# A change to a kernel

A Trainium2 kernel in raw Bass. Each change is traced through the code before it is run; then its result is given, and at the end why.

## The inputs

From the reference program:

~~~python
D_MODEL = 1024
BATCH = 1
SEQ = 512
DEPTH = 1
ROPE_THETA = 10000.0
NORM_EPS = 1e-6
GN_EPS = 1e-5
RET_HEADS = 4
RET_DK = 64
RET_DV = 128
RET_CHUNK = 128
NSA_HEADS = 8
NSA_KV_HEADS = 2
NSA_DK = 64
NSA_GROUP = NSA_HEADS // NSA_KV_HEADS
CMP_BLOCK = 32
CMP_STRIDE = 16
CMP_HID = 256
SLC_BLOCK = 64
SLC_TOPK = 16
SLC_LOCAL = 2
WINDOW = 512
NSA_QBLOCK = 128
SEL_BIG = 1e9
NEG = -1e30
D_RET = RET_HEADS * RET_DV
D_NSA = NSA_HEADS * NSA_DK
D_MIX = D_RET + D_NSA
RET_QK = RET_HEADS * RET_DK
NSA_KV = NSA_KV_HEADS * NSA_DK
NSA_GATES = 3 * NSA_HEADS
SPLITS = [RET_QK, RET_QK, D_RET, D_RET, D_NSA] + [NSA_KV] * 6 + [NSA_GATES]
IN_COLS = sum(SPLITS)
D_FF = 2816
CONV_WIDTH = 3
MIX_WIDTH = D_MODEL
HGRN_WIDTH = MIX_WIDTH // 2
CONV_WIDTH_2 = MIX_WIDTH - HGRN_WIDTH
HGRN_HEAD_DIM = 128
HGRN_HEADS = HGRN_WIDTH // HGRN_HEAD_DIM
CONV_GROUPS = 4
CONV_GROUP_DIM = CONV_WIDTH_2 // CONV_GROUPS
CONV_TAPS = 3
CHUNK = 64
IN_COLS_2 = 4 * HGRN_WIDTH + 3 * CONV_WIDTH_2
def setup_inputs(seed=0):
    out = dict(first_inputs(seed))
    for name, value in second_inputs(seed + 1).items():
        if name != "x":
            out[name + "_2"] = value
    return out
def setup_inputs(seed=0):
    import zlib
    import numpy as np
    out = dict(_drawn_inputs(seed))
    spreads = {}
    factors = {'ret_gn_w': 2.928,
     'cmp_k_pos': 44.85,
     'cmp_v_pos': 4.394,
     'norm_ffn_post': 3.514,
     'norm1_w_2': 6.204,
     'hgrn_onorm_w_2': 25.125,
     'conv_onorm_w_2': 64.0,
     'norm2_w_2': 22.139,
     'final_norm_w_2': 7.759}
    for name, (base, spread) in spreads.items():
        noise = np.random.default_rng([zlib.crc32(name.encode()), seed]).standard_normal(out[name].shape)
        drawn = base * np.exp(spread * noise) if base else spread * noise
        out[name] = __import__('jax').numpy.asarray(drawn.astype(out[name].dtype))
    for name, factor in factors.items():
        out[name] = (out[name] * factor).astype(out[name].dtype)
    return out
~~~

## The kernel

This version passes the check below. Parts that the changes do not touch are left out, as marked.

~~~python
from contextlib import ExitStack
import numpy as np
import concourse.bass as bass
from concourse import mybir
F32 = mybir.dt.float32
F32R = mybir.dt.float32r
U32 = mybir.dt.uint32
I32 = mybir.dt.int32
ACT = mybir.ActivationFunctionType
ALU = mybir.AluOpType
AX = mybir.AxisListType.X
P = 128
D = 1024
S = 512
NT = S // P
# ... lines 16 to 24 left out
DK = 64
# ... lines 26 to 30 left out
GROUP = 8
NGRP = P // GROUP
PH, PK, TOPK = 8, 128, 16
PHASES = [("win", 24), ("cmp", 8), ("ada", 6 * NK), ("wout", 8), ("up", 2 * NF), ("down", NF),
          ("win2", 28), ("wout2", 8), ("query", 16), ("experts", 2 * P)]
FIRST = {}
# ... lines 37 to 41 left out
def constants():
# ... lines 43 to 64 left out
    cols["iota"] = np.tile(i.astype(f), (P, 1))
# ... lines 66 to 86 left out
def build(nc, d):
    const_at, n_const = offsets(CONST_COLS)
    param_at, n_param = offsets(PARAM_COLS)
    with ExitStack() as ctx:
# ... lines 91 to 94 left out
        def over(parent, name, first, cols, dt):
            return nc.alloc_sbuf_tensor_at(name, [P, cols], dt, offset=(place[parent] + 31) // 32 * 32 + 4 * first)[:, :]
        sems = {}
        def sem(name):
            if name not in sems:
                sems[name] = ctx.enter_context(nc.semaphore(name))
            return sems[name]
        CON, PAR = sb("CON", n_const), sb("PAR", n_param)
        X = sb("X", NT * D)[:, :].rearrange("p (t n) -> p t n", t=NT)
# ... lines 104 to 113 left out
        A = sb("A", 22528)
        PS = ctx.enter_context(nc.psum_tensor("PS", [P, 8, 512], F32))
        def con(name):
            o, w = const_at[name]
            return CON[:, o:o + w]
        def par(name, a=0, b=None):
            o, w = param_at[name]
            return PAR[:, o + a:o + (w if b is None else b)]
        used_misc = [0]
        def misc(n):
            used_misc[0] += n
            assert used_misc[0] <= 1024
            return MISC[:, used_misc[0] - n:used_misc[0]]
        ident = con("ident")
        sumsq, rstd = misc(4), misc(4)
        def wait(eng, s, v):
            if not (isinstance(v, int) and v <= 0):
                eng.wait_ge(sem(s), v)
        phase = {"pe": 0, "act": 0, "dve": 0}
        def barrier(eng, who):
            phase[who] += 1
            eng.drain().then_inc(sem("phase_ended"), 1)
            eng.wait_ge(sem("phase_ended"), 3 * phase[who])
        def link_for(eng, name):
            count = [0]
            def link(ins):
# ... lines 140 to 145 stand in the diff
        def plus(c, n):
            return (c[0] + n, c[1], c[2])
        def number(c, n=0):
            return c[0] + n + c[2] * c[1] if not isinstance(c[1], int) else c[0] + n
# ... lines 150 to 153 left out
        def split_high(act, c, w=CW):
# ... lines 155 to 157 left out
            wait(act, "chunk_used", number(c, 1 - RING))
            nc.scalar.activation(WHr[:, slot(c), 0:w], RAW[:, slot(c), 0:w], ACT.Copy).then_inc(sem("high_done"), 1)
        def split_low(dve, c, w=CW):
# ... lines 161 to 163 left out
            nc.vector.tensor_tensor(WLr[:, slot(c), 0:w], RAW[:, slot(c), 0:w], WH[:, slot(c), 0:w],
                                    ALU.subtract).then_inc(sem("low_done"), 1)
        def mm3(out, L, R, first, last):
            nc.tensor.matmul(out, L[0], R[0], start=first, stop=False)
            nc.tensor.matmul(out, L[0], R[1], start=False, stop=False)
            return nc.tensor.matmul(out, L[1], R[0], start=False, stop=last)
        def mm_t(pe, c, out, rhs=None, n=S):
# ... lines 171 to 173 left out
            for k in range(NK):
                r = (HHr[:, k, :], HLr[:, k, :]) if rhs is None else rhs(k)
                last = mm3(out, (wh[:, k, :], wl[:, k, :]), r, k == 0, k == NK - 1)
            last.then_inc(sem("chunk_used"), 1)
        def mm_n2(pe, c, q, bank, w=512):
# ... lines 179 to 181 left out
            for kk in range(2):
                k = 2 * q + kk
                for t in range(NT):
                    ts = slice(t * P, (t + 1) * P)
# ... lines 186 to 188 left out
        def mm_n1(pe, c, L, first, final):
            pe.wait_ge(sem("low_done"), number(c, 1))
            for t in range(NT):
                ts = slice(t * P, (t + 1) * P)
                for h in range(2):
                    hs = slice(h * 512, (h + 1) * 512)
# ... lines 195 to 198 left out
        JUNK = A[:, 4096:5120]
        TMP = A[:, 5120:6144].rearrange("p (r n) -> p r n", r=2)
# ... lines 201 to 203 left out
        def rms_act(act, link, src, tag, n=NT):
            for t in range(n):
                ins = nc.scalar.activation(JUNK if len(src(t).shape) == 2 else JUNK.rearrange("p (a b) -> p a b", a=2),
# ... lines 207 to 209 left out
            ins.then_inc(sem("rms_squares"), 1)
            act.wait_ge(sem("rms_mean"), NORMS.index(tag) + 1)
            nc.scalar.activation(rstd, rstd, ACT.Sqrt).then_inc(sem("rms_root"), 1)
        def rms_dve(dve, link, tag):
            dve.wait_ge(sem("rms_squares"), NORMS.index(tag) + 1)
            nc.vector.tensor_scalar(rstd, sumsq, 1.0 / D, EPS, ALU.mult, ALU.add).then_inc(sem("rms_mean"), 1)
# ... lines 216 to 224 left out
        def turn_dve(dve, link, tag, scale, bias=None, ready=None):
            for k in range(NK):
                n = NK * TURNS.index(tag) + k
                dve.wait_ge(sem("tile_turned"), n + 1)
                wait(dve, "tile_high", n - 1)
                sc = scale(k)
                if sc is None:
                    ins = nc.vector.tensor_copy(TMP[:, k % 2, :], PS[:, k, :])
                elif bias is None:
                    ins = nc.vector.tensor_scalar(TMP[:, k % 2, :], PS[:, k, :], sc, None, ALU.mult)
                else:
                    ins = nc.vector.tensor_scalar(TMP[:, k % 2, :], PS[:, k, :], sc, bias(k), ALU.mult, ALU.add)
                ins.then_inc(sem("tile_scaled"), 1)
                dve.wait_ge(sem("tile_high"), n + 1)
                link(nc.vector.tensor_tensor(HLr[:, k, :], TMP[:, k % 2, :], HH[:, k, :], ALU.subtract))
        def turn_act(act, tag):
            for k in range(NK):
                act.wait_ge(sem("tile_scaled"), NK * TURNS.index(tag) + k + 1)
                nc.scalar.activation(HHr[:, k, :], TMP[:, k % 2, :], ACT.Copy).then_inc(sem("tile_high"), 1)
        def norm_turn(eng, who, tag, link=None, scale=None, bias=None):
# ... lines 245 to 255 left out
            barrier(eng, who)
        def banks(t):
            return PS[:, 2 * t:2 * t + 2, :]
        def add_normed(eng, who, tag, link=None):
            barrier(eng, who)
            if who == "act":
                rms_act(eng, link, banks, tag)
            elif who == "dve":
# ... lines 264 to 267 left out
                eng.wait_ge(sem("row_landed"), 16 * {"mixpost": 1, "ffpost": 2}[tag])
# ... lines 269 to 271 left out
            barrier(eng, who)
        PJ = A[:, 0:NT * IN_COLS].rearrange("p (t n) -> p t n", t=NT)
# ... lines 274 to 288 left out
        def rope_dve(link):
            for t in range(NT):
                for o, n in ((RQ, 8), (NQ, 8), (KSL, 2), (KWN, 2)):
                    src = PJ[:, t, o:o + n * DK].rearrange("p (h x) -> p h x", x=DK)
# ... lines 293 to 318 left out
        CT = PJ[:, 0, RQ:RQ + 512], PJ[:, 1, RQ:RQ + 512]
        E4 = R1[:, 0:1024].rearrange("p (t h n) -> p t h n", t=NT, h=NH)
        PTC = R1[:, 1024:2048].rearrange("p (u t) -> p u t", u=8)
        mx4, z4 = misc(32), misc(32)
        gates = misc(NT * 24).rearrange("p (t g h) -> p t g h", t=NT, g=3)
# ... lines 324 to 326 left out
        nmax, zsum = misc(64), misc(64)
# ... lines 328 to 333 left out
        CA = misc(8)
        CABr = over("HH", "CAB", 2048, 2048, F32R).rearrange("p (s k n) -> p s k n", s=2, k=NK)
        CAB = CABr.bitcast(F32)
        MOD = misc(32)
# ... lines 338 to 345 left out
        HQ, HF, HG, HV, CB, CC, CX = (reg(n) for n in range(7))
        HK, SC8, SC9 = reg(7), reg(8), reg(9)
        RST = A[:, 20992:22528]
        LEVEL = RST[:, 0:1024].bitcast(U32).rearrange("p (n t) -> p n t", n=8)
        STATE = RST.rearrange("p (c h n) -> p c h n", c=3, h=4)
        lb, oml, lbt = misc(4), misc(4), misc(12)
        eb = misc(16)
# ... lines 353 to 355 left out
        XF = X.rearrange("p t n -> p (t n)")
        TV = XF[:, 0:1024].rearrange("p (t f k) -> p t f k", t=NT, f=16)
        TIU = XF[:, 1024:2048].rearrange("p (t f k) -> p t f k", t=NT, f=16)
        BV = XF[:, 2048:2304].rearrange("p (r h k) -> p r h k", r=2, h=PH)
        BI = XF[:, 2304:2432].rearrange("p (h k) -> p h k", h=PH)
# ... lines 361 to 371 stand in the diff
        OHB = A[:, 18432:20480].rearrange("p (r n) -> p r n", r=16)
        WGTr = over("A", "WGT", 0, 16384, F32R).rearrange("p (b s i t) -> p b s i t", b=2, s=2, i=GROUP)
        WGT = WGTr.bitcast(F32)
# ... lines 375 to 381 left out
        def experts(eng, step):
            cx = FIRST["experts"]
            step((cx, 0, 0), 0, 0, True, False)
            with eng.Fori(0, (NGRP - 2) // 2) as i:
# ... lines 386 to 393 left out
        def _(sp):
            def load(c, src, w=CW):
                v = number(c, 1 - RING)
                wait(sp, "low_done", v)
                dst = RAW[:, slot(c), 0:w]
                if len(src.shape) == 3:
                    dst = dst.rearrange("p (a b) -> p a b", a=src.shape[1])
                sp.dma_start(dst, src).then_inc(sem(f"raw_landed{slot(c)}"), 16)
# ... lines 402 to 409 left out
            def looped(name, n, src, per=4):
                c0 = FIRST[name]
                with sp.Fori(0, n // per) as i:
                    for j in range(per):
                        load((c0 + j, i, per), src(i * per + j))
            c0 = FIRST["ada"]
            ada = dr["w_ada"].rearrange("(k p) (v n) -> v k p n", p=P, v=6)
            with sp.Fori(0, 6) as i:
# ... lines 418 to 446 left out
        def _(pool):
# ... lines 448 to 461 left out
            pool.wait_ge(sem("phase_ended"), 3 * 14)
            pool.dma_start(ROW[:, :], dr["final_w"].partition_broadcast(P)).then_inc(sem("row_landed"), 16)
            pool.dma_start(RST[:, 0:1024], dr["levels"].bitcast(F32)).then_inc(sem("levels_landed"), 16)
# ... lines 465 to 494 stand in the diff
            pool.wait_ge(sem("out_ready"), NT)
            pool.dma_start(dr["out"].rearrange("(t p) n -> p t n", p=P), X).then_inc(sem("out_landed"), 16)
            pool.wait_ge(sem("out_landed"), 16)
# ... lines 498 to 500 left out
        def _(act):
# ... lines 502 to 508 left out
            for b in range(6):
# ... lines 510 to 514 left out
                for t in range(NT):
                    last = nc.scalar.activation(PJ[:, t, b * 512:b * 512 + w], PS[:, 4 * (b % 2) + t, 0:w], ACT.Copy)
# ... lines 517 to 521 left out
            for n in range(20):
                act.wait_ge(sem("head_turned"), n + 1)
                dst = RT[0:64, n, :] if n < 8 else QT[0:64, n - 8, :] if n < 16 else KT[0:64, n - 16, :]
                nc.scalar.activation(dst, PS[0:64, n % 8, :], ACT.Copy,
# ... lines 526 to 530 left out
            for w in range(2):
                act.wait_ge(sem("cmp_turned"), w + 1)
                for g in range(2):
                    last = nc.scalar.activation(CT[g], PS[:, g, :], ACT.Copy)
                last.then_inc(sem("cmp_stored"), 1)
                act.wait_ge(sem("blk_ready"), w + 1)
                nc.scalar.activation(BLHr, BLK, ACT.Copy).then_inc(sem("blk_high"), 1)
# ... lines 538 to 540 left out
                for f in range(2):
                    for g in range(2):
                        src = PS[:, 2 + f, 32 * g:32 * g + 32]
# ... lines 544 to 556 left out
            nc.scalar.activation(E4, E4, ACT.Exp).then_inc(sem("cmp_exp"), 1)
# ... lines 558 to 562 left out
            for s in range(len(units) + 1):
                if s < len(units):
# ... lines 565 to 567 left out
                    wait(act, "at_turned", s - 1)
# ... lines 569 to 571 left out
                if u >= 0 and u % 2 == 0:
                    w = (units[u][1] + 1) * P
                    act.wait_ge(sem("at_turned"), u + 1)
                    wait(act, "at_pv", u - 1)
                    nc.scalar.activation(PT[:, u % 2, 0:w], PS[:, 2 + u % 2, 0:w], ACT.Copy).then_inc(sem("at_stored0"), 1)
# ... lines 577 to 579 left out
                elif v in (0, 1, 3, 4) and k == NK:
                    act.wait_ge(sem("chunk_used"), FIRST["ada"] + NK * (v + 1))
                    wait(act, "mod_taken", v)
# ... lines 583 to 605 left out
            for k in range(NF):
                if k == 0:
                    for m in range(3):
                        nc.scalar.activation(GSHr[:, m, :], GT[:, m, :], ACT.Copy).then_inc(sem("gt_high"), 1)
# ... lines 610 to 617 left out
            nc.scalar.activation(lbt[:, 4:12], lbt[:, 4:12], ACT.Exp).then_inc(sem("lb_exp"), 1)
            norm_turn(act, "act", "pre3", link)
            c0 = FIRST["win2"]
            for m in range(24):
# ... lines 622 to 624 left out
                src = PS[:, m % 4, :]
                if kind == 0:
                    ins = nc.scalar.activation(HQ[:, n, :], src, ACT.Copy)
                elif kind == 1:
                    nc.scalar.activation(HF[:, n, :], src, ACT.Sigmoid)
                    ins = nc.scalar.activation(HK[:, n, :], src, ACT.Sigmoid, scale=-1.0)
                elif kind == 2:
                    ins = nc.scalar.activation(HG[:, n, :], src, ACT.Silu)
                else:
                    ins = nc.scalar.activation((CB, CC, CX)[kind - 3][:, n, :], src, ACT.Copy)
                ins.then_inc(sem("p2_stored"), 1)
# ... lines 636 to 638 left out
            for t in range(NT):
                nc.scalar.activation(HV[:, t, :], PS[:, 4 + t, :], ACT.Copy)
# ... lines 641 to 648 left out
            for n, m in enumerate(LEVELS):
                act.wait_ge(sem("lv_diff"), n + 1)
                e = flat(CC).rearrange("p (b s m) -> p b s m", s=2, m=m)
                nc.scalar.activation(e[:, :, 0, :], e[:, :, 0, :], ACT.Exp, scale=-1.0)
                nc.scalar.activation(e[:, :, 1, :], e[:, :, 1, :], ACT.Exp).then_inc(sem("lv_exp"), 1)
            barrier(act, "act")
            nc.scalar.activation(CC, CX, ACT.Exp)
            nc.scalar.activation(eb, flat(CX)[:, 127::128], ACT.Exp)
            act.wait_ge(sem("dk_diff"), 1)
            nc.scalar.activation(SC9, SC9, ACT.Exp).then_inc(sem("dk_exp"), 1)
            act.wait_ge(sem("kd_turned"), 1)
            for h in range(4):
                last = nc.scalar.activation(SC8[:, h, 0:384], PS[:, 4 + h, 0:384], ACT.Copy)
# ... lines 662 to 667 left out
            nc.scalar.activation(HHr[:, 0:4, :], SC8, ACT.Copy)
            nc.scalar.activation(HHr[:, 4:8, :], CB, ACT.Copy).then_inc(sem("y2_high"), 1)
# ... lines 670 to 675 left out
            for m in range(17):
                if m < 16:
                    split_high(act, (c0 + m + LEAD, 0, 0))
                    act.wait_ge(sem("chunk_used"), c0 + m + 1)
                    wait(act, "keys_scored", m - 1)
                    nc.scalar.activation(QE[:, m % 2, :], PS[:, m % 4, :], ACT.Copy).then_inc(sem("query_stored"), 1)
                if m >= 1:
                    n = m - 1
                    act.wait_ge(sem("keys_scored"), n + 1)
                    nc.scalar.activation(SS[:, :, n, :], PS[:, 4 + n % 4, :].rearrange("p (t n) -> p t n", t=NT),
                                         ACT.Copy).then_inc(sem("scores_stored"), 1)
            barrier(act, "act")
# ... lines 688 to 700 stand in the diff
                    def onehot(i, r):
                        rows = OHA[:, 8 * r:8 * r + 8, :]
                        act.wait_ge(sem("rows_apart"), i * 2 + (8 * u + r + 1))
                        nc.scalar.activation(rows, rows, ACT.Square).then_inc(sem("rows_squared"), 1)
                        act.wait_ge(sem("rows_squared"), i * 2 + (8 * u + r + 1))
                        nc.scalar.activation(rows, rows, ACT.Relu, bias=1.0, scale=-1.0).then_inc(sem("rows_ready"), 1)
                    def store(i, qs):
                        for q in qs:
                            act.wait_ge(sem("gm_ready"), i * 4 + (16 * u + q + 5))
                            dst = STG[:, u % 2].rearrange("p i t -> p t i")[:, bass.ds(i * 16 + 4 * q, 4), :]
                            nc.scalar.activation(dst, PS[:, q, :].rearrange("p (t n) -> p t n", t=4), ACT.Copy)\
                                .then_inc(sem("gm_stored"), 1)
                    onehot(0, 0)
                    onehot(0, 1)
                    wait(act, f"gates_written{u % 2}", 16 * (u // 2))
                    store(0, (0, 1))
                    with act.Fori(1, 4) as i:
                        onehot(i, 0)
                        store(i - 1, (2, 3))
                        onehot(i, 1)
                        store(i, (0, 1))
# ... lines 722 to 727 stand in the diff
            act.sem_inc(sem("gelu_done"), 4)
            def load_gates(e, m):
                act.dma_start(GR_[:, m % 4, :].rearrange("p (u t) -> p u t", t=HALF),
                              gm.rearrange("u p i t -> i p u t")[e]).then_inc(sem(f"gates_landed{m % 4}"), 16)
            def high(e, m, b):
                act.wait_ge(sem("w_done"), e + 3)
                nc.scalar.activation(WGTr[:, b, 0, m, :], WF[:, m % 2, :], ACT.Copy).then_inc(sem("w_high"), 1)
# ... lines 735 to 761 left out
        def _(dve):
# ... lines 763 to 776 left out
            for u in range(4 * RH):
# ... lines 778 to 780 left out
                if j == 0:
                    wait(dve, "rt_out", h - 1)
# ... lines 783 to 794 left out
            nc.vector.tensor_scalar(var, var, GN_EPS, None, ALU.add).then_inc(sem("gn_var"), 1)
# ... lines 796 to 806 left out
            for w in range(2):
                o = (KCM, VCM)[w]
                for t in range(NT):
                    src = PJ[:, t, o:o + 128].rearrange("p (g x) -> p g x", g=2).unsqueeze(2).to_broadcast([P, 2, 2, 64])
# ... lines 811 to 814 left out
                for jj in range(2):
                    for g in range(2):
                        ps = slice(64 * jj, 64 * jj + 64)
                        for half in range(2):
                            src = CT[g][ps, :].rearrange("p (n k j) -> p k n j", k=8, j=2)[:, :, half:half + 31, jj]
# ... lines 820 to 824 left out
                nc.vector.tensor_tensor(BLLr, BLK, BLH, ALU.subtract).then_inc(sem("blk_low"), 1)
                for q in range(4):
                    split_low(dve, (FIRST["cmp"] + 4 * w + q + LEAD, 0, 0))
                if w == 0:
                    dve.wait_ge(sem("kc_ready"), 1)
                    src = PS[0:64, 4, 0:64]
# ... lines 831 to 879 left out
            for s in range(len(units) + 2):
# ... lines 881 to 887 left out
                if 0 <= u < len(units) and u % 2 == 1:
                    w = (units[u][1] + 1) * P
                    dve.wait_ge(sem("at_turned"), u + 1)
                    wait(dve, "at_pv", u - 1)
# ... lines 892 to 896 left out
                elif v < 6 and k == NK and v % 3 == 2:
# ... lines 898 to 900 left out
                    nc.vector.tensor_tensor(g2, g2, PS[:, 6:8, :], ALU.add).then_inc(sem("mod_taken"), 1)
# ... lines 902 to 934 left out
            with dve.Fori(0, NF // 2) as i:
                for j in range(4):
                    split_low(dve, (cu + j + LEAD, i, 4))
                    dve.wait_ge(sem("up_tap"), i * 4 + (j + 1))
                    nc.vector.scalar_tensor_tensor(CV[:, j, 1:], PS[:, j, 0:S - 1], ffc[:, i * 4 + j, 1:2], CV[:, j, 1:],
                                                   ALU.mult, ALU.add).then_inc(sem("up_mid"), 1)
                    dve.wait_ge(sem("up_mid"), i * 4 + (j + 1))
                    nc.vector.scalar_tensor_tensor(CV[:, j, 2:], PS[:, j, 0:S - 2], ffc[:, i * 4 + j, 0:1], CV[:, j, 2:],
                                                   ALU.mult, ALU.add).then_inc(sem("up_conv"), 1)
# ... lines 944 to 966 left out
            nc.vector.tensor_tensor(lbt[:, 8:12], l1, lbt[:, 0:4], ALU.subtract).then_inc(sem("lb_shifted"), 1)
# ... lines 968 to 991 left out
            nc.vector.tensor_scalar(CC, PS[:, 0:4, :], 1.0 / P, EPS, ALU.mult, ALU.add).then_inc(sem("cv_mean"), 1)
# ... lines 993 to 1017 left out
            for n, m in enumerate(LEVELS):
# ... lines 1019 to 1024 left out
                wait(dve, "lv_scores", 4 * n)
# ... lines 1026 to 1034 left out
            nc.vector.tensor_tensor(flat(SC9).rearrange("p (b x) -> p b x", x=P), b[:, :, P - 1:P].to_broadcast([P, 16, P]), b,
                                    ALU.subtract).then_inc(sem("dk_diff"), 1)
# ... lines 1037 to 1040 left out
            for c in range(3):
                dve.wait_ge(sem("kv_ready"), c + 1)
                for h in range(4):
# ... lines 1044 to 1046 left out
                    else:
                        last = nc.vector.scalar_tensor_tensor(STATE[:, c, h, :], STATE[:, c - 1, h, :],
                                                              eb[:, 4 * h + c:4 * h + c + 1], ps, ALU.mult, ALU.add)
# ... lines 1050 to 1052 left out
            nc.vector.tensor_scalar(SC9, PS[:, 4:8, :], 1.0 / P, EPS, ALU.mult, ALU.add).then_inc(sem("o_mean"), 1)
            dve.wait_ge(sem("o_root"), 1)
            link(nc.vector.reciprocal(SC9, SC9))
# ... lines 1056 to 1061 left out
            nc.vector.tensor_tensor(HLr[:, 0:4, :], SC8, HH[:, 0:4, :], ALU.subtract)
            nc.vector.tensor_tensor(HLr[:, 4:8, :], CB, HH[:, 4:8, :], ALU.subtract)
# ... lines 1064 to 1067 left out
            for t in range(NT):
                x2 = XN[:, t, :].rearrange("p (a b) -> p a b", a=2)
                link(nc.vector.tensor_tensor(x2, banks(t), GATE[:, 0, :].rearrange("p (a b) -> p a b", a=2), ALU.mult))
                nc.vector.tensor_tensor(X[:, t, :], X[:, t, :], XN[:, t, :], ALU.add)
            barrier(dve, "dve")
# ... lines 1073 to 1083 stand in the diff
                split_low(dve, (c0 + m + LEAD, 0, 0))
                if m >= 1:
                    dve.wait_ge(sem("scores_stored"), m)
                    for t in range(NT):
                        best16(TV[:, t, m - 1, :], TI[:, t, m - 1, :], SS[:, t, m - 1, :], WORK[:, 0:PK])
            dve.wait_ge(sem("scores_stored"), 16)
            for t in range(NT):
                best16(TV[:, t, 15, :], TI[:, t, 15, :], SS[:, t, 15, :], WORK[:, 0:PK])
# ... lines 1092 to 1146 stand in the diff
            dve.drain().then_inc(sem("acc_done"), 1)
            dve.wait_ge(sem("acc_done"), 1)
            nc.vector.memset(WF[:, 0, 0:1], 0.0).then_inc(sem("w_done"), 2)
            def step(c, g8, b, u, v):
                n = 0
                for half in range(2):
                    if u:
                        for m in range(4 * half, 4 * half + 4):
# ... lines 1155 to 1161 left out
                            nc.vector.tensor_tensor(WGTr[:, b, 1, m, :], WF[:, m % 2, :], WGT[:, b, 0, m, :],
                                                    ALU.subtract).then_inc(sem("w_low"), 1)
                            n += 1
                    if v:
# ... lines 1166 to 1169 left out
                        for t in range(NT):
                            acc = YA[:, t, half * 512:(half + 1) * 512]
                            last = nc.vector.tensor_tensor(acc, acc, PS[:, t, :], ALU.add)
# ... lines 1173 to 1176 left out
            for t in range(NT):
                link(nc.vector.tensor_tensor(YA[:, t, :], YA[:, t, :], GATE[:, 1, :], ALU.mult))
                link(nc.vector.tensor_tensor(X[:, t, :], YA[:, t, :], XN[:, t, :], ALU.add))
# ... lines 1180 to 1186 left out
        def _(pe):
            pe.wait_ge(sem("const_landed"), 16)
            norm_turn(pe, "pe", "pre1")
            for b in range(6):
                w = 512 if b < 5 else TAIL
                wait(pe, "proj_stored", b - 1)
# ... lines 1193 to 1196 left out
            for n in range(20):
                wait(pe, "head_stored", n - 7)
# ... lines 1199 to 1211 left out
            for h in range(RH):
                for j in range(NT):
                    u = 4 * h + j
                    wait(pe, "rt_decayed", u - 3)
# ... lines 1216 to 1278 left out
            for s in range(len(units) + 2):
                if s < len(units):
                    b, t, h = units[s]
                    wait(pe, "at_exp", s - 1)
# ... lines 1283 to 1287 left out
                if v < 6 and k < NK:
                    if k == 0:
                        wait(pe, "mod_taken", v)
                    c = (FIRST["ada"] + NK * v + k, 0, 0)
                    pe.wait_ge(sem("low_done"), number(c, 1))
                    for half in range(2):
                        hs = slice(half * 512, (half + 1) * 512)
# ... lines 1295 to 1314 left out
                if u >= 0:
# ... lines 1316 to 1318 left out
                    if h == 0:
                        wait(pe, "at_taken", n - 1)
# ... lines 1321 to 1345 left out
            for m in range(24):
                wait(pe, "p2_stored", m - 3)
# ... lines 1348 to 1356 left out
            for n in range(8):
# ... lines 1358 to 1360 left out
                for h in range(4):
                    wait(pe, "lv_taken", 4 * (n - 2) + h + 1)
# ... lines 1363 to 1368 left out
            for h in range(4):
                for c in range(3):
                    cs = slice(c * P, (c + 1) * P)
# ... lines 1372 to 1380 left out
            for c in range(4):
                wait(pe, "state_ready", c)
                cs = slice(c * P, (c + 1) * P)
# ... lines 1384 to 1389 left out
            for h in range(4):
                last = nc.tensor.matmul(PS[:, 4 + h, :], con("ones"), SC9[:, h, :], start=True, stop=True)
# ... lines 1392 to 1399 left out
            for m in range(17):
                if m < 16:
                    wait(pe, "query_stored", m - 3)
                    mm_t(pe, (c0 + m, 0, 0), PS[:, m % 4, :])
                if m >= 1:
                    n = m - 1
                    pe.wait_ge(sem("query_stored"), n + 1)
                    wait(pe, "scores_stored", n - 3)
                    for t in range(NT):
                        last = nc.tensor.matmul(PS[:, 4 + n % 4, t * P:(t + 1) * P], QE[:, n % 2, t * P:(t + 1) * P],
                                                SUBK[:, n, :], start=True, stop=True)
                    last.then_inc(sem("keys_scored"), 1)
# ... lines 1412 to 1417 stand in the diff
                    wait(pe, "list_stored", t)
# ... lines 1419 to 1437 stand in the diff
                for half in range(2):
                    if u:
                        for m in range(4 * half, 4 * half + 4):
# ... lines 1441 to 1443 left out
                    if v:
                        pe.wait_ge(sem("acc_done"), (g8 // 4 + (half - 1)) if isinstance(g8, int)
                                   else (acc_of(c) + half))
                        for q in range(4):
# ... lines 1448 to 1450 left out
                            for r in range(2):
                                i2 = 2 * q + r
                                for t in range(NT):
                                    ts = slice(t * P, (t + 1) * P)
                                    rs = slice(r * 512, (r + 1) * 512)
# ... lines 1456 to 1459 left out
            def acc_of(c):
                s_ = (c[0] - FIRST["experts"] - GROUP) // (2 * GROUP)
                return c[1] * 4 + (2 * s_ + 1)
# ... lines 1463 to 1518 left out
~~~

## The check

Each version is built for the chip and then run in the instruction-level simulator with its race detector on. The run must end, and the outputs must be finite and agree with the reference within bounds. A version can fail by a data race, a semaphore race, a deadlock, NaN or inf, wrong values, a read of memory that it has not written, or a refusal by the build. The simulator fills memory that was never written with NaN and refuses most reads of bytes that still belong to an earlier tile. The race detector takes semaphore waits and drains, with what follows from them, as order. Queue order serves between TensorE's matmuls and transposes, except in the row-tile case below; on another engine it does not order a compute instruction's write after an earlier compute instruction's read, whatever the distance. It also counts as data races, when nothing orders them, two engines on one PSUM bank and 32-partition quadrant, reads included; two matmuls from different row tiles of one tiling mode into one bank and quadrant; and two Pool instructions in which different Q7 cores both read or both write the same 16 partitions, the cores being counted from each operand's start partition. A wait on an engine's compute instruction covers its earlier compute instructions. Most reads of SBUF or PSUM bytes last written under another tensor's name are refused, padding included.

## Change 1, to the kernel above

~~~diff
--- before.py
+++ after.py
@@ -140,6 +140,17 @@
                 count[0] += 1
                 ins.then_inc(sem(name), 1)
                 eng.wait_ge(sem(name), count[0])
+            def in_loop(i, times, body):
+                first, done = count[0], [0]
+                def count_only(ins):
+                    done[0] += 1
+                    ins.then_inc(sem(name), 1)
+                    eng.wait_ge(sem(name), i * per_turn + (first + done[0]))
+                per_turn = body(None, i)
+                body(count_only, i)
+                assert done[0] == per_turn
+                count[0] = first + times * per_turn
+            link.in_loop = in_loop
             return link
         def slot(c):
             return c[0] % RING
@@ -361,11 +372,13 @@
         CAND, CAND2 = XF[:, 2432:2688], XF[:, 2688:2944]
         PAB = XF[:, 2944:3200].rearrange("p (s u) -> p s u", s=2)
         N12 = XF[:, 3200:3712].rearrange("p (r s u) -> p r s u", r=2, s=2)
-        TF = XF[:, 3712:3968].rearrange("p (f k) -> p f k", f=16)
+        TFf = XF[:, 3712:3968]
+        TF = TFf.rearrange("p (s h k) -> p s h k", s=2, h=PH)
         WORK = XF[:, 3968:4096]
         EQ = A[:, 20480:21504].rearrange("p (h k a) -> p h k a", h=PH // 2, k=TOPK)
         LST = A[:, 21504:22272].rearrange("p (r l t) -> p r l t", r=2, l=3)
-        zg = misc(8)
+        zg, zs8, BEST, BESTI = misc(8), misc(8), misc(16), misc(16)
+        BESTIu = BESTI.bitcast(U32)
         HALF = 64
         STG = A[:, 0:16384].rearrange("p (r i t) -> p r i t", r=2, i=P)
         OHA = A[:, 16384:18432].rearrange("p (r n) -> p r n", r=16)
@@ -465,30 +478,29 @@
             pool.wait_ge(sem("phase_ended"), 3 * 20)
             pool.dma_start(dr["x3"], X).then_inc(sem("x3_saved"), 16)
             pool.dma_start(SUBK, dr["subk"]).then_inc(sem("subkeys_landed"), 16)
-            def numbers(t, n):
-                wait(pool, "eq_summed", 4 * t + n)
-                hs = slice(4 * (n % 2), 4 * (n % 2) + 4)
-                p3 = PAB[:, n // 2, :].rearrange("p (h k) -> p h k", h=PH)[:, hs].unsqueeze(3)
+            def places_apart(t, i):
+                pool.wait_ge(sem("eq_summed"), i + (4 * t + 1))
+                p3 = PAB.rearrange("p s u -> p (s u)")[:, bass.ds(i * 64, 64)].rearrange("p (h k) -> p h k", k=TOPK).unsqueeze(3)
                 it = con("iota")[:, 0:TOPK].unsqueeze(1).unsqueeze(1)
                 nc.gpsimd.tensor_tensor(EQ, p3.to_broadcast([P, PH // 2, TOPK, TOPK]),
                                         it.to_broadcast([P, PH // 2, TOPK, TOPK]), ALU.subtract).then_inc(sem("eq_ready"), 1)
-            for s_ in range(NT + 2):
-                if s_ < NT:
-                    pool.wait_ge(sem("places_ready"), s_ + 1)
-                    numbers(s_, 0)
-                t = s_ - 2
-                if t >= 0:
-                    pool.wait_ge(sem("list_stored"), t + 1)
-                    with pool.Fori(0, 8) as i:
-                        for r in range(2):
-                            pool.wait_ge(sem("gm_ready"), i * 4 + (32 * t + 2 * r + 2))
-                            rows = OHA[:, 8 * r:8 * r + 8, :]
-                            nums = LST[:, t % 2, 0, bass.ds(i * 16 + 8 * r, 8)].unsqueeze(2).to_broadcast([P, 8, P])
-                            nc.gpsimd.tensor_tensor(rows, con("iota").unsqueeze(1).to_broadcast([P, 8, P]), nums,
-                                                    ALU.subtract).then_inc(sem("rows_apart"), 1)
-                if s_ < NT:
-                    for n in range(1, 4):
-                        numbers(s_, n)
+            def rows_apart(t, i):
+                for r in range(4):
+                    pool.wait_ge(sem("gm_ready"), i * 8 + (32 * t + 2 * r + 2))
+                    rows = OHA[:, 8 * (r % 2):8 * (r % 2) + 8, :]
+                    nums = LST[:, t % 2, 0, bass.ds(i * 32 + 8 * r, 8)].unsqueeze(2).to_broadcast([P, 8, P])
+                    nc.gpsimd.tensor_tensor(rows, con("iota").unsqueeze(1).to_broadcast([P, 8, P]), nums,
+                                            ALU.subtract).then_inc(sem("rows_apart"), 1)
+            for s_ in range(1, NT + 2):
+                if s_ <= NT:
+                    pool.wait_ge(sem("places_ready"), s_)
+                if s_ >= 2:
+                    pool.wait_ge(sem("list_stored"), s_ - 1)
+                with pool.Fori(0, 4) as i:
+                    if s_ <= NT:
+                        places_apart(s_ - 1, i)
+                    if s_ >= 2:
+                        rows_apart(s_ - 2, i)
             pool.wait_ge(sem("phase_ended"), 3 * 24)
             pool.dma_start(XN, dr["x3"]).then_inc(sem("x3_back"), 16)
             pool.wait_ge(sem("x3_back"), 16)
@@ -688,13 +700,6 @@
             act.sem_inc(sem("gm_stored"), 4)
             gm = dr["gate_matrices"]
             for s_ in range(NT + 2):
-                if s_ < NT:
-                    act.wait_ge(sem("best_shifted"), s_ + 1)
-                    nc.scalar.activation(BV[:, s_ % 2], BV[:, s_ % 2], ACT.Exp).then_inc(sem("best_exp"), 1)
-                if 1 <= s_ <= NT:
-                    act.wait_ge(sem("list_turned"), s_)
-                    nc.scalar.activation(LST[:, (s_ - 1) % 2], PS[:, 4, 0:3 * P].rearrange("p (l t) -> p l t", l=3), ACT.Copy)\
-                        .then_inc(sem("list_stored"), 1)
                 for u in (2 * s_ - 4, 2 * s_ - 3):
                     if u < 0:
                         continue
@@ -722,6 +727,13 @@
                     store(3, (2, 3))
                     act.wait_ge(sem("gm_stored"), 16 * (u + 1) + 4)
                     act.dma_start(gm[u], STG[:, u % 2]).then_inc(sem(f"gates_written{u % 2}"), 16)
+                if 1 <= s_ <= NT:
+                    act.wait_ge(sem("list_turned"), s_)
+                    nc.scalar.activation(LST[:, (s_ - 1) % 2], PS[:, 4, 0:3 * P].rearrange("p (l t) -> p l t", l=3), ACT.Copy)\
+                        .then_inc(sem("list_stored"), 1)
+                if s_ < NT:
+                    act.wait_ge(sem("best_shifted"), s_ + 1)
+                    nc.scalar.activation(BV[:, s_ % 2], BV[:, s_ % 2], ACT.Exp).then_inc(sem("best_exp"), 1)
             barrier(act, "act")
             cx = FIRST["experts"]
             nc.scalar.preload_act_table(ACT.Gelu)
@@ -1073,11 +1085,15 @@
             norm_turn(dve, "dve", "pre4", link, lambda k: MOD[:, 24 + k:25 + k], lambda k: MOD[:, 16 + k:17 + k])
             TI = TIU.bitcast(U32)
             c0 = FIRST["query"]
-            def best16(vals, idx, src, work):
-                link(nc.vector.max(vals[:, 0:8], src))
+            def best16(vals, idx, src, work, link=link):
+                def link_max(ins):
+                    link(ins)
+                    dve.wait_ge(sem("x3_saved"), 16)
+                dve.wait_ge(sem("x3_saved"), 16)
+                link_max(nc.vector.max(vals[:, 0:8], src))
                 nc.vector.max_index(idx[:, 0:8], vals[:, 0:8], src)
-                link(nc.vector.match_replace(work, vals[:, 0:8], src, -3.0e38))
-                link(nc.vector.max(vals[:, 8:16], work))
+                link_max(nc.vector.match_replace(work, vals[:, 0:8], src, -3.0e38))
+                link_max(nc.vector.max(vals[:, 8:16], work))
                 link(nc.vector.max_index(idx[:, 8:16], vals[:, 8:16], work))
             dve.wait_ge(sem("x3_saved"), 16)
             for m in range(16):
@@ -1092,55 +1108,69 @@
             barrier(dve, "dve")
             BIu = BI.bitcast(U32)
             PABu = PAB.bitcast(U32)
-            def pairs(t, h):
+            TVf = TV.rearrange("p t f k -> p (t f k)")
+            def pairs(link, t, i, h):
                 cand = CAND.rearrange("p (a b) -> p a b", a=TOPK)
-                link(nc.vector.tensor_tensor(cand, TV[:, t, 2 * h, :].unsqueeze(2).to_broadcast([P, TOPK, TOPK]),
-                                             TV[:, t, 2 * h + 1, :].unsqueeze(1).to_broadcast([P, TOPK, TOPK]), ALU.add))
-                best16(BV[:, t % 2, h, :], BIu[:, h, :], CAND, CAND2)
-            def summed(t, n):
-                dve.wait_ge(sem("eq_ready"), 4 * t + n + 1)
+                a = TVf[:, bass.ds(i * 64 + (256 * t + 32 * h), TOPK)]
+                b = TVf[:, bass.ds(i * 64 + (256 * t + 32 * h + TOPK), TOPK)]
+                link(nc.vector.tensor_tensor(cand, a.unsqueeze(2).to_broadcast([P, TOPK, TOPK]),
+                                             b.unsqueeze(1).to_broadcast([P, TOPK, TOPK]), ALU.add))
+                best16(BEST, BESTIu, CAND, CAND2, link)
+                nc.vector.tensor_copy(BV[:, t % 2].rearrange("p h k -> p (h k)")[:, bass.ds(i * 32 + 16 * h, TOPK)], BEST)
+                link(nc.vector.tensor_copy(BIu.rearrange("p h k -> p (h k)")[:, bass.ds(i * 32 + 16 * h, TOPK)], BESTIu))
+            def summed(link, t, i):
+                dve.wait_ge(sem("eq_ready"), i + (4 * t + 1))
                 for h in range(PH // 2):
-                    num = TF[:, 8 * (n % 2) + 2 * h + n // 2, :].unsqueeze(1).to_broadcast([P, TOPK, TOPK])
+                    num = TFf[:, bass.ds(i * 64 + 16 * h, TOPK)].unsqueeze(1).to_broadcast([P, TOPK, TOPK])
                     last = nc.vector.scalar_tensor_tensor(EQ[:, h], EQ[:, h], 0.0, num, ALU.is_equal, ALU.mult)
                 link(last)
-                nc.vector.tensor_reduce(N12[:, t % 2, n // 2, (n % 2) * 64:(n % 2) * 64 + 64],
+                nc.vector.tensor_reduce(N12[:, t % 2].rearrange("p s u -> p (s u)")[:, bass.ds(i * 64, 64)],
                                         EQ.rearrange("p h k a -> p (h k) a"), AX, ALU.add).then_inc(sem("eq_summed"), 1)
+            def gated_rows(t, i, js):
+                for j in js:
+                    if j % 4 == 0:
+                        dve.wait_ge(sem("gm_ready"), i * 8 + (32 * t + j // 4 + 1))
+                    tok = i * 32 + j
+                    nc.vector.tensor_scalar(OHB[:, j % 16, :], con("iota"), LST[:, t % 2, 1, bass.ds(tok, 1)],
+                                            LST[:, t % 2, 2, bass.ds(tok, 1)], ALU.is_equal, ALU.mult)\
+                        .then_inc(sem("onehot_ready"), 1)
+            dve.sem_inc(sem("eq_summed"), 1)
             for s_ in range(NT + 2):
                 if s_ < NT:
                     wait(dve, "list_turned", s_ - 1)
-                    for h in range(PH):
-                        pairs(s_, h)
-                        if s_ >= 1 and h % 2 == 1:
-                            summed(s_ - 1, h // 2)
-                    link(nc.vector.tensor_copy(zg, BV[:, s_ % 2, :, 0]))
-                    nc.vector.tensor_tensor(BV[:, s_ % 2], BV[:, s_ % 2], zg.unsqueeze(2).to_broadcast([P, PH, TOPK]),
+                if s_ >= 2:
+                    dve.wait_ge(sem("list_stored"), s_ - 1)
+                def turn(link, i):
+                    if link is None:
+                        return (12 if s_ < NT else 0) + (1 if 1 <= s_ <= NT else 0)
+                    for h in range(2):
+                        if s_ >= 2:
+                            gated_rows(s_ - 2, i, range(16 * h, 16 * h + 8))
+                        if s_ < NT:
+                            pairs(link, s_, i, h)
+                        if s_ >= 2:
+                            gated_rows(s_ - 2, i, range(16 * h + 8, 16 * h + 16))
+                    if 1 <= s_ <= NT:
+                        summed(link, s_ - 1, i)
+                with dve.Fori(0, 4) as i:
+                    link.in_loop(i, 4, turn)
+                if 1 <= s_ <= NT:
+                    t = s_ - 1
+                    dve.wait_ge(sem("best_exp"), t + 1)
+                    dve.wait_ge(sem("eq_summed"), 4 * t + 5)
+                    link(nc.vector.tensor_reduce(zg, BV[:, t % 2], AX, ALU.add))
+                    link(nc.vector.reciprocal(zg, zg))
+                    nc.vector.tensor_tensor(BV[:, t % 2], BV[:, t % 2], zg.unsqueeze(2).to_broadcast([P, PH, TOPK]),
+                                            ALU.mult).then_inc(sem("list_ready"), 1)
+                if s_ < NT:
+                    link(nc.vector.tensor_copy(zs8, BV[:, s_ % 2, :, 0]))
+                    nc.vector.tensor_tensor(BV[:, s_ % 2], BV[:, s_ % 2], zs8.unsqueeze(2).to_broadcast([P, PH, TOPK]),
                                             ALU.subtract).then_inc(sem("best_shifted"), 1)
                     bi = BIu.rearrange("p h k -> p (h k)")
                     nc.vector.tensor_scalar(PABu[:, 0], bi, 4, None, ALU.logical_shift_right)
                     link(nc.vector.tensor_scalar(PABu[:, 1], bi, 15, None, ALU.bitwise_and))
-                    nc.vector.tensor_copy(TF, TI[:, s_])
+                    nc.vector.tensor_copy(TF, TI[:, s_].rearrange("p (h s) k -> p s h k", s=2))
                     nc.vector.tensor_copy(PAB, PABu).then_inc(sem("places_ready"), 1)
-                elif s_ == NT:
-                    for n in range(4):
-                        summed(s_ - 1, n)
-                if 1 <= s_ <= NT:
-                    t = s_ - 1
-                    dve.wait_ge(sem("best_exp"), t + 1)
-                    link(nc.vector.tensor_reduce(zg, BV[:, t % 2], AX, ALU.add))
-                    link(nc.vector.reciprocal(zg, zg))
-                    nc.vector.tensor_tensor(BV[:, t % 2], BV[:, t % 2], zg.unsqueeze(2).to_broadcast([P, PH, TOPK]),
-                                            ALU.mult).then_inc(sem("list_ready"), 1)
-                t = s_ - 2
-                if t >= 0:
-                    dve.wait_ge(sem("list_stored"), t + 1)
-                    with dve.Fori(0, 8) as i:
-                        for j in range(16):
-                            if j % 4 == 0:
-                                dve.wait_ge(sem("gm_ready"), i * 4 + (32 * t + j // 4 + 1))
-                            tok = i * 16 + j
-                            ins = nc.vector.tensor_scalar(OHB[:, j, :], con("iota"), LST[:, t % 2, 1, bass.ds(tok, 1)],
-                                                          LST[:, t % 2, 2, bass.ds(tok, 1)], ALU.is_equal, ALU.mult)
-                            ins.then_inc(sem("onehot_ready"), 1)
             barrier(dve, "dve")
             for t in range(NT):
                 nc.vector.memset(YA[:, t, :], 0.0)
@@ -1412,6 +1442,18 @@
             barrier(pe, "pe")
             pe.sem_inc(sem("gm_ready"), 4)
             for s_ in range(1, NT + 2):
+                t = s_ - 2
+                if t >= 0:
+                    with pe.Fori(0, 8) as i:
+                        for q in range(4):
+                            pe.wait_ge(sem("gm_stored"), i * 4 + (32 * t + q + 1))
+                            if q % 2 == 0:
+                                pe.wait_ge(sem("rows_ready"), i * 2 + (16 * t + q // 2 + 1))
+                            for j in range(4 * q, 4 * q + 4):
+                                pe.wait_ge(sem("onehot_ready"), i * 16 + (P * t + j + 1))
+                                last = nc.tensor.matmul(PS[:, q, (j % 4) * P:(j % 4 + 1) * P], OHA[:, j, :], OHB[:, j, :],
+                                                        start=True, stop=True)
+                            last.then_inc(sem("gm_ready"), 1)
                 if s_ <= NT:
                     t = s_ - 1
                     pe.wait_ge(sem("list_ready"), t + 1)
@@ -1419,19 +1461,6 @@
                     for n, src in enumerate((N12[:, t % 2, 0], N12[:, t % 2, 1], BV[:, t % 2].rearrange("p h k -> p (h k)"))):
                         last = nc.tensor.transpose(PS[:, 4, n * P:(n + 1) * P], src, ident)
                     last.then_inc(sem("list_turned"), 1)
-                t = s_ - 2
-                if t < 0:
-                    continue
-                with pe.Fori(0, 8) as i:
-                    for q in range(4):
-                        pe.wait_ge(sem("gm_stored"), i * 4 + (32 * t + q + 1))
-                        if q % 2 == 0:
-                            pe.wait_ge(sem("rows_ready"), i * 2 + (16 * t + q // 2 + 1))
-                        for j in range(4 * q, 4 * q + 4):
-                            pe.wait_ge(sem("onehot_ready"), i * 16 + (P * t + j + 1))
-                            last = nc.tensor.matmul(PS[:, q, (j % 4) * P:(j % 4 + 1) * P], OHA[:, j, :], OHB[:, j, :],
-                                                    start=True, stop=True)
-                        last.then_inc(sem("gm_ready"), 1)
             barrier(pe, "pe")
             def step(c, g8, b, u, v):
                 n = 0
~~~

### Trace

1. Hunks in diff order.
- `link_for`: adds `link.in_loop`, with loop-indexed waits on the link semaphore.
- Aliases: `TF` becomes `[p, s, h, k]`; `TFf`, `zs8`, `BEST`, `BESTI` are new (40 more `misc` columns).
- Pool: `numbers` becomes `places_apart(t, i)`; `rows_apart` now covers 32 tokens per trip; both share one 4-trip loop (`eq_summed`, `eq_ready`, `gm_ready`, `rows_apart`).
- ACT: the list store (PSUM bank 4 to `LST`) and the exp of `BV` move behind the unit work.
- DVE `best16`: a link argument and waits on `x3_saved`.
- DVE main part: rolled into 4 trips interleaving `gated_rows`, `pairs`, `summed`; `eq_summed` starts at 1; the normalisation now precedes the shift.
- PE: the one-hot matmuls of tile s_-2 move ahead of the transposes of tile s_-1.

2. Does `in_loop` count correctly? `pairs` links once for the sum, then three `link_max` and one `link` in `best16`, then one for the `BIu` copy: 6. Two heads give 12; `summed` gives 1. `turn(None, i)` returns 12 at s_=0, 13 at s_=1..3, 1 at s_=4, 0 at s_=5. Trip 0 at s_=1 waits first+1..first+13, trip 3 waits first+40..first+52, and `count[0] = first + times * per_turn` continues from there. The assertion `done[0] == per_turn` holds for every s_.

3. Do the new indices address the same data? `TVf` offset `i*64 + 256*t + 32*h` is field 2(2i+h) of tile t; +16 is its partner. `BV` and `BI` offset `i*32+16*h` is head 2i+h. In `summed`, offset 64i+16h in (s, h, k) is s=i//2, head 4(i%2)+h, matching old n=i. `TF` is filled by `rearrange("p (h s) k -> p s h k", s... )` in effect, from f=2h+s. `PAB` and `N12` flat offset i*64 use the same split. At i=3: s=1, columns 64..127. The indices agree with the old numbering.

4. Are the DVE hazards closed inside `pairs`? `BEST` and `BESTI` are written by `max` and `max_index` before either copy; the last `max_index` is linked and its wait covers earlier DVE instructions. The `BV` copy is unlinked, but the following `BIu` copy is linked, so the next head may overwrite `BEST`. `CAND` readers (`max`, `max_index`, `match_replace`) and `CAND2` readers end before that same link. Values in `BESTI` are below 256, which fp32 holds exactly. The extra `x3_saved` waits have one increment of 16 and are already met.

5. Who may still read the buffers that trip s_ overwrites? `BV[:, s_ % 2]` and `N12[:, (s_-1) % 2]`: `wait(dve, "list_turned", s_ - 1)` at s_=2 requires 1, so the transposes of tile 0 are done before `BV` slot 0 is reused. `N12` slot 0 is reused only at s_=3, under list_turned 2. At s_=4 that wait is absent, but `list_stored` 3 is awaited, which follows the third transpose. Old `zg` was used twice; now `zg` feeds the multiply and `zs8` the shift, so the shift copy overwrites nothing that the multiply still reads. The linked `zs8` copy also covers the multiply before the next `zg` reduce.

6. Can `PAB`, `TF` or `EQ` be overwritten early? `summed(s_-1, 3)` waits eq_ready 4(s_-1)+4, so Pool's last `PAB` read is complete before the shift writes `PABu`. `TF` readers are covered by `link(last)`. Pool writes `EQ` only at eq_summed i+4t+1: with the initial 1, t=0,i=0 needs 1; i=1 needs 2, after one reduce; t=1,i=0 needs 5; t=3,i=3 needs 16. The DVE wait `4 * t + 5` is 5 for tile 0, after four reduces. The first reduce itself needs eq_ready, hence the initial increment, so no other increment can meet the first wait.

7. One-hot counts. For DVE group G=32t+8i+j//4 the wait is gm_ready G+1; PE starts it at 4, so group 4 waits 5, the release of `OHB` rows 0..3. Middle trip i=2, j=16: 8·2+4+1=21, meaning 17 groups finished, group 16 among them; it frees rows 0..3 for group 20. Pool half H=4i+r waits 2H+2: H=2 needs 6, groups 0 and 1 finished, freeing `OHA` rows 0..7. At i=3, r=3 it needs 32, groups 26 and 27 finished. PE still waits per token for `onehot_ready` and per half for `rows_ready`.

8. Could the merged loops block one another? At s_=2, Pool trip 0 does `places_apart(1, 0)`, needing eq_summed 5, already there. Halves 0 and 1 need gm_ready 2 and 4, initial. DVE writes tokens 0..15 with waits 1..4, then token 16 waits 5. PE group 0 needs `gm_stored` 1 (initial 4), rows_ready 1 and tokens 0..3: all available. Half 2 needs 6, half 3 needs 8, both from groups 0..3, whose tokens are already issued. DVE reaches `summed(1, 0)` with eq_ready 5 issued at Pool's trip start.
Pool trip 1 needs eq_summed 6, from DVE trip 0. DVE trip 1 tokens 32..47 wait 9..12, groups 4..7, which need from Pool and DVE only Pool trip 0's halves and DVE trip 0's tokens. Token 48 waits 13, group 8, which needs half 4, after that eq_summed 6. Group 8 also needs gm_stored 9, group 4 stored; ACT's `store(1, (0, 1))` precedes `onehot(2, 0)`.
Between units, ACT's half 8 needs Pool trip 2, so eq_summed 7, so DVE trip 1's end at gm_ready 16, groups up to 11, within ACT's unit 0. No cycle appears.

9. Do the moved ACT and PE blocks keep the tile handshake? At s_=1 ACT waits list_turned 1, stores, then waits best_shifted 2. DVE at s_=1 needs best_exp 1, produced at ACT s_=0, then gives list_ready 1, then best_shifted 2. PE s_=1 transposes after list_ready 1. At s_=2 DVE needs list_stored 1 and later best_exp 2, both from ACT s_=1. PE s_=2 finishes tile 0's groups, then needs list_ready 2 and list_stored 1. At s_=5 all parties handle tile 3 only, with list_stored 4. The handshake advances on each trip.

10. Is `LST` or bank 4 reused early now? ACT at s_=3 writes `LST[:, 0]` for tile 2. Its tile 0 readers on DVE and Pool ran at s_=2, and ACT has finished tile 0's units through `gm_ready`, which follows `onehot_ready` and `rows_ready`. Bank 4 is rewritten only after `wait(pe, "list_stored", t)`, kept in context; the moved matmuls use banks 0..3 under `gm_stored`. Pool's operands all start at partition 0, so each core keeps its own partitions.

11. Space: 40 columns more, checked by `used_misc[0] <= 1024`. Printed requests come to roughly 430; some are left out, so the total cannot be formed. The loop slices use `bass.ds` on free dimensions, a form this kernel already uses on the same engines.

12. No fault was found. The riskiest access is the DVE copy into `BV[:, t % 2]` while PE may be transposing the older tile; `wait(dve, "list_turned", s_ - 1)` closes it. The riskiest wait is Pool's `places_apart` ahead of `rows_apart` in one loop; `dve.sem_inc(sem("eq_summed"), 1)` and the trip order close it. The version should pass, with the unseen `misc` total as the residual doubt.

Verdict before the run: it passes the check (chance of passing: 86 in 100).

### Result

The version passed the check.

## Why change 1 passed

A near version deadlocked:

~~~text
DeadlockException: Deadlock detected!
simulate(): machine quiescent with 13 timeline(s) still parked — deadlock:
  Core 0: PE waits for DVE, DVE waits for PE.
  The program has branches, so an instruction said to be still to come may never run.
  Core 0: PE is stuck at I-14047 (EventSemaphore, just before kernel.py:1446): list_ready (Sem232) is 1 and must be >= 2. DVE I-7032 (TensorTensor, kernel.py:1159) would add 1, but comes 69 instructions after I-16482, where DVE is stuck; 2 more instructions would add to it.
  Core 0: DVE is stuck at I-16482 (FusedRegOps, just before kernel.py:1130): gm_ready (Sem120) is 4 and must be >= 5. PE I-14083 (
~~~

From that version to this one (the hunks that bear on the fault; one other is left out):

~~~diff
--- before.py
+++ after.py
@@ -701,11 +701,4 @@
             gm = dr["gate_matrices"]
             for s_ in range(NT + 2):
-                if s_ < NT:
-                    act.wait_ge(sem("best_shifted"), s_ + 1)
-                    nc.scalar.activation(BV[:, s_ % 2], BV[:, s_ % 2], ACT.Exp).then_inc(sem("best_exp"), 1)
-                if 1 <= s_ <= NT:
-                    act.wait_ge(sem("list_turned"), s_)
-                    nc.scalar.activation(LST[:, (s_ - 1) % 2], PS[:, 4, 0:3 * P].rearrange("p (l t) -> p l t", l=3), ACT.Copy)\
-                        .then_inc(sem("list_stored"), 1)
                 for u in (2 * s_ - 4, 2 * s_ - 3):
                     if u < 0:
@@ -735,4 +728,11 @@
                     act.wait_ge(sem("gm_stored"), 16 * (u + 1) + 4)
                     act.dma_start(gm[u], STG[:, u % 2]).then_inc(sem(f"gates_written{u % 2}"), 16)
+                if 1 <= s_ <= NT:
+                    act.wait_ge(sem("list_turned"), s_)
+                    nc.scalar.activation(LST[:, (s_ - 1) % 2], PS[:, 4, 0:3 * P].rearrange("p (l t) -> p l t", l=3), ACT.Copy)\
+                        .then_inc(sem("list_stored"), 1)
+                if s_ < NT:
+                    act.wait_ge(sem("best_shifted"), s_ + 1)
+                    nc.scalar.activation(BV[:, s_ % 2], BV[:, s_ % 2], ACT.Exp).then_inc(sem("best_exp"), 1)
             barrier(act, "act")
             cx = FIRST["experts"]
@@ -1439,4 +1443,16 @@
             pe.sem_inc(sem("gm_ready"), 4)
             for s_ in range(1, NT + 2):
+                t = s_ - 2
+                if t >= 0:
+                    with pe.Fori(0, 8) as i:
+                        for q in range(4):
+                            pe.wait_ge(sem("gm_stored"), i * 4 + (32 * t + q + 1))
+                            if q % 2 == 0:
+                                pe.wait_ge(sem("rows_ready"), i * 2 + (16 * t + q // 2 + 1))
+                            for j in range(4 * q, 4 * q + 4):
+                                pe.wait_ge(sem("onehot_ready"), i * 16 + (P * t + j + 1))
+                                last = nc.tensor.matmul(PS[:, q, (j % 4) * P:(j % 4 + 1) * P], OHA[:, j, :], OHB[:, j, :],
+                                                        start=True, stop=True)
+                            last.then_inc(sem("gm_ready"), 1)
                 if s_ <= NT:
                     t = s_ - 1
@@ -1446,17 +1462,4 @@
                         last = nc.tensor.transpose(PS[:, 4, n * P:(n + 1) * P], src, ident)
                     last.then_inc(sem("list_turned"), 1)
-                t = s_ - 2
-                if t < 0:
-                    continue
-                with pe.Fori(0, 8) as i:
-                    for q in range(4):
-                        pe.wait_ge(sem("gm_stored"), i * 4 + (32 * t + q + 1))
-                        if q % 2 == 0:
-                            pe.wait_ge(sem("rows_ready"), i * 2 + (16 * t + q // 2 + 1))
-                        for j in range(4 * q, 4 * q + 4):
-                            pe.wait_ge(sem("onehot_ready"), i * 16 + (P * t + j + 1))
-                            last = nc.tensor.matmul(PS[:, q, (j % 4) * P:(j % 4 + 1) * P], OHA[:, j, :], OHB[:, j, :],
-                                                    start=True, stop=True)
-                        last.then_inc(sem("gm_ready"), 1)
             barrier(pe, "pe")
             def step(c, g8, b, u, v):
~~~

The weakest place is tile turn `s_` = 2. The DVE loop now writes tile 0's one-hot rows before it gives `list_ready` 2. Token 16 (`i` = 0, `j` = 16) waits `gm_ready` 0 + 4 + 1 = 5. The counter starts at 4, so PE must finish group 0 first.

PE can do so because its one-hot loop now stands ahead of `pe.wait_ge(sem("list_ready"), t + 1)`. ACT serves its units before it waits `list_turned` 2 or `best_shifted` 3, so group 0 gets its `rows_ready` 1. The `list_stored` 1 that the turn needs came from `s_` = 1.

The near version had PE wait `list_ready` 2 ahead of the matmuls. Its message shows exactly this pair: PE at `list_ready` 1, needing 2; DVE at `gm_ready` 4, needing 5, with the `list_ready` increment I-7032 69 instructions after its stuck point. There ACT too waits `best_shifted` 3 before the units, and DVE gives that only after its loop. The printed part of the message does not name ACT, so that second cycle is read from the code; moving the PE block alone was not run and would likely still hang.

The rule comes from code and message: each engine's stream takes its waits in program order, so a consumer placed behind a wait on the producer's later work never runs when the producer must wait for that consumer before it gets there.

On a chip. No chip run of this version is shown, and a pass in the simulator leaves that open.

The trace in hindsight. Steps 8 and 9 decided it. Step 8 found that token 16 needs group 0, and step 9 has PE finish tile 0's groups, "then needs list_ready 2", which is the order that the near version lacked. Step 12 ranks `places_apart` as the riskiest wait and does not name the moved PE and ACT blocks.

Step 11's "roughly 430" is off: the printed `misc` requests, the new 40 columns included, add to 420. That step also rested on left-out requests. The pass settles its doubt, since `assert used_misc[0] <= 1024` held. The counts of steps 2, 6, 7 and 8 recount correctly.

To carry over. When work is interleaved into a loop that precedes a handshake, list for each partner engine which waits now stand before the work that the loop needs. With real semaphore values, check that none of these waits is for something the looping engine gives only after the loop.
